# A change to a kernel

A Trainium2 kernel in Tile. Each change is traced through the code before it is run; then its result is given, and at the end why.

## The inputs

From the reference program:

~~~python
D_MODEL = 1024
BATCH = 1
SEQ = 256
DEPTH = 2
HEAD_DIM = 64
SB_HEADS = 8
MOBA_HEADS = 8
SB_WIDTH = SB_HEADS * HEAD_DIM
MOBA_WIDTH = MOBA_HEADS * HEAD_DIM
SB_Q_BLOCK = 128
MOBA_BLOCK = 256
MOBA_TOPK = 3
MOBA_Q_CHUNK = 128
ROPE_THETA = 500000.0
ROPE_DIM = HEAD_DIM // 4
D_FF = -(-8 * D_MODEL // (3 * 256)) * 256
DEEPNORM_ALPHA = (2 * DEPTH) ** 0.25
DEEPNORM_BETA = (8 * DEPTH) ** -0.25
LN_EPS = 1e-5
IN_COLS = 3 * SB_WIDTH + 3 * MOBA_WIDTH + 2 * D_MODEL
kernel_name = "hybrid_stickbreaking_moba_swiglu_deepnorm"
_drawn_inputs = setup_inputs
def setup_inputs(seed: int = 0) -> dict:
    key = jax.random.key(seed)
    ks = jax.random.split(key, 12)
    nrm = lambda k, shape, s: jax.random.normal(k, shape, jnp.float32) * s
    L = DEPTH
    return {
        "x": jax.random.normal(ks[0], (BATCH, SEQ, D_MODEL), jnp.float32),
        "w_in": nrm(ks[1], (L, D_MODEL, IN_COLS), D_MODEL ** -0.5),
        "w_branch_sb": nrm(ks[2], (L, SB_WIDTH, D_MODEL), SB_WIDTH ** -0.5),
        "w_branch_moba": nrm(ks[3], (L, MOBA_WIDTH, D_MODEL), MOBA_WIDTH ** -0.5),
        "w_out": nrm(ks[4], (L, D_MODEL, D_MODEL), D_MODEL ** -0.5 * DEEPNORM_BETA),
        "ln_mix_g": 1.0 + nrm(ks[5], (L, D_MODEL), 0.02),
        "ln_mix_b": nrm(ks[6], (L, D_MODEL), 0.02),
        "w_ffn_gate": nrm(ks[7], (L, D_MODEL, D_FF), D_MODEL ** -0.5),
        "w_ffn_up": nrm(ks[8], (L, D_MODEL, D_FF), D_MODEL ** -0.5),
        "w_ffn_down": nrm(ks[9], (L, D_FF, D_MODEL), D_FF ** -0.5 * DEEPNORM_BETA),
        "ln_ffn_g": 1.0 + nrm(ks[10], (L, D_MODEL), 0.02),
        "ln_ffn_b": nrm(ks[11], (L, D_MODEL), 0.02),
    }
def setup_inputs(seed=0):
    import zlib
    import numpy as np
    out = dict(_drawn_inputs(seed))
    spreads = {}
    factors = {}
    for name, (base, spread) in spreads.items():
        noise = np.random.default_rng([zlib.crc32(name.encode()), seed]).standard_normal(out[name].shape)
        drawn = base * np.exp(spread * noise) if base else spread * noise
        out[name] = __import__('jax').numpy.asarray(drawn.astype(out[name].dtype))
    for name, factor in factors.items():
        out[name] = (out[name] * factor).astype(out[name].dtype)
    return out
~~~

## The kernel

This version passes the check below. Parts that the changes do not touch are left out, as marked.

~~~python
from contextlib import ExitStack
import concourse.bass as bass
import concourse.tile as tile
from concourse import mybir
from concourse._compat import with_exitstack
F32 = mybir.dt.float32
F32R = mybir.dt.float32r
AF = mybir.ActivationFunctionType
OP = mybir.AluOpType
AX = mybir.AxisListType
PSUM = bass.MemoryType.PSUM
P = 128
DEPTH = 2
D = 1024
S = 256
KC = D // P
DH = 64
WIDTH = 512
NPAIR = 4
D_FF = 2816
NFC = D_FF // P
ROPE = 16
THETA = 500000.0
ALPHA = (2 * DEPTH) ** 0.25
EPS = 1e-5
NEG = -1e30
GCOLS = 1024
NG_LAYER = 122
DOWN = ((0, (4, 5), (6, 7), 1, (8, 9), 2, (10, 11), 3, (12, 13), 14, 15, 16, 17, 18, 19, 20, 21),
        (0, (4, 5), (6, 7), 1, (8, 9), 2, (10, 11), 3, (12, 13), 16, (14, 15), 17, 18, 19, 20, 21))
STEPS = [[e for d in down for e in
          ([("n", d)] if isinstance(d, int) else [("b", d[1]), ("a", d[0]), ("t", d[0]), ("u", d[0])])]
         for down in DOWN]
BASE = [sum(NG_LAYER - NFC + len(x) for x in STEPS[:l]) for l in range(DEPTH + 1)]
EARLY = [*range(8), 8, 14, 9, 15, 20, 24, 21, 25, *range(10, 14), *range(16, 20), 22, 23, *range(26, 40)]
NACT = 12
NWIDE = 2
NTOK_FC = 4
class Weave:
    def __init__(self):
        self.t = self.act_t = self.dve_t = self.pool_t = 0.0
        self.sides = []
        self.busy = False
    def act(self, e, n, f, *args, **kw):
        f(*args, **kw)
        self.act_t = max(self.act_t, e) + n / 1200.0 + ACT_FIXED
        return self.act_t + HOP
    def dve(self, e, n, f, *args, **kw):
        f(*args, **kw)
        self.dve_t = max(self.dve_t, e) + n / 960.0 + DVE_FIXED
        return self.dve_t + HOP
    def pool(self, e, f, *args, **kw):
        f(*args, **kw)
        self.pool_t = max(self.pool_t, e) + 0.3
        return self.pool_t + HOP
    def add(self, gen, due=0.0, last=False):
        side = [gen, due]
        self.sides.insert(len(self.sides) if last or not self.sides else len(self.sides) - 1, side)
        return side
    def _step(self, side):
        self.busy = True
        try:
            side[1] = next(side[0])
        except StopIteration:
            self.sides.remove(side)
        self.busy = False
    def tick(self):
        if self.busy:
            return
        for side in list(self.sides):
            while side in self.sides and side[1] <= self.t:
                self._step(side)
    def start(self, gen):
        side = self.add(gen)
        if not self.busy:
            self._step(side)
        return side
    def finish(self, sides):
        left = [s for s in sides if s in self.sides]
        while left:
            side = min(left, key=lambda s: s[1])
            self._step(side)
            left = [s for s in left if s in self.sides]
class WeightStream:
    def __init__(self, nc, pool, w, total, weave, rings):
        self.nc, self.pool, self.w, self.total, self.weave = nc, pool, w, total, weave
        self.loaded, self.split = 0, NWHOLE
        self.done = -1
        self.current = 0
        self.rings = rings
        self._lay()
        self.dma_t = 1.7
        self.raw, self.parts, self.there, self.ready, self.dma = {}, {}, {}, {}, {}
    def _lay(self):
        self.place, self.after, there, c = [], [], [], 0
# ... lines 96 to 108 left out
    def _pieces(self, g):
        if kind(g) == "a":
            return [slice(0, 512)]
        n = 2 if g < 4 else 1
        c = GCOLS // n
        return [slice(i * c, (i + 1) * c) for i in range(n)]
    def load(self, upto, between=lambda g, i: None):
        while self.loaded < self.total:
# ... lines 117 to 127 left out
            t = self.pool.tile([P, GCOLS], F32, tag="raw", name=f"raw{g}", bufs=NRAW)
# ... lines 129 to 135 left out
    def by_dma(self, g):
        l, r = where(g)
        return r < NG_LAYER - NFC and r in BY_DMA[l] or self.aside(g)
    def aside(self, g):
        l, r = where(g)
        r -= NG_LAYER - NFC
        return r >= 0 and STEPS[l][r][0] == "n" and STEPS[l][r][1] in ASIDE[l]
    def put_aside(self, l, places):
        for g, parts in zip(filter(self.aside, range(BASE[l], BASE[l + 1])), places):
            self.parts[g] = parts
            self.dma[g] = self.weave.add(self.dma_line(g), self.weave.t)
    def dma_line(self, g):
        nc, weave = self.nc, self.weave
        hi, lo = self.parts[g]
        nc.gpsimd.dma_start(hi, self.w[place(g)], max_dma_last_dim=4096)
        yield weave.t + DMA_HI
        if self.aside(g):
            e = weave.pool(weave.t, nc.gpsimd.tensor_scalar, lo, hi.bitcast(F32), -1.0, None, op0=OP.mult) + 2.7
        else:
            e = weave.act(weave.t, GCOLS, nc.scalar.mul, lo, hi.bitcast(F32), -1.0)
        yield e
        nc.gpsimd.dma_start(lo, self.w[place(g)], accum_op=OP.add, max_dma_last_dim=4096)
        self.ready[g] = weave.t + DMA_LO
    def line(self):
        nc, weave = self.nc, self.weave
# ... lines 161 to 203 left out
    def piece(self, g, i, e):
        if i == 0:
            self.parts[g] = tuple(ring[:, self.place[g]:self.place[g] + GCOLS] for ring in self.rings)
        (hi, lo), t, sl = self.parts[g], self.raw[g], self._pieces(g)[i]
        n = sl.stop - sl.start
        e = self.weave.act(e, n, self.nc.scalar.copy, hi[:, sl], t[:, sl])
        self.ready[g] = self.weave.dve(e, n, self.nc.vector.tensor_sub, lo[:, sl], t[:, sl], hi[:, sl].bitcast(F32))
        if sl.stop == GCOLS:
            self.raw.pop(g)
            self.split += 1
            self.load(g + 1 + NRAW)
    def used(self, g):
        self.done = max(self.done, g)
    def take(self, g):
        self.current = max(self.current, g)
        while self.split <= g:
            self.weave._step(self.side)
        while g in self.dma and g not in self.ready:
            self.weave._step(self.dma[g])
        self.weave.t = max(self.weave.t, self.ready[g])
        return self.parts[g]
LINES = 64
RING = 10 * GCOLS + LINES
NRAW = 6
NWHOLE = 1
START = (("x00", 4.4), ("x10", 5.4), ("x01", 6.4), ("w10", 6.4), ("w11", 7.4), ("x11", 7.4), ("w20", 8.2), ("x02", 9.0),
         ("w21", 9.7), ("x12", 10.3), ("w30", 11.0), ("w31", 11.7))
BY_DMA = ((18, 23, 28, 33, 38), (18, 23, 28, 33, 38))
ASIDE = ((), ())
X_AFTER = {(2, 0): (0, 2), (2, 1): (1, 2)}
NSPLIT = 10
HOLD = (8, 5)
FINE = 4
N_WARM = 8
LEAD = 2
DMA_HI = 6.0
DMA_LO = 6.5
BACKLOG = 0.37
HOP = 0.21
ACT_FIXED = 0.08
DVE_FIXED = 0.06
MARGIN = 0.29
LATE = 1.8
def place(g):
    l, r = where(g)
    if r >= NG_LAYER - NFC:
        r = NG_LAYER - NFC + STEPS[l][r - (NG_LAYER - NFC)][1]
    return l * NG_LAYER + (EARLY[r] if r < len(EARLY) else r)
def where(g):
    l = sum(g >= b for b in BASE[1:-1])
    return l, g - BASE[l]
def kind(g):
    l, r = where(g)
    return "n" if r < NG_LAYER - NFC else STEPS[l][r - (NG_LAYER - NFC)][0]
def shift(r):
    if 8 <= r < 16 or 24 <= r < 48 or 64 <= r < 100:
        return 16
    return 0
@with_exitstack
def hybrid_trunk_kernel(ctx: ExitStack, tc: tile.TileContext, w, xT_in, x_in, ln_in,
                        ident_in, mask_in, rope_in, out):
    nc = tc.nc
    big = ctx.enter_context(tc.tile_pool(name="big", bufs=1))
    wpool = ctx.enter_context(tc.tile_pool(name="wpool", bufs=1))
    acts = ctx.enter_context(tc.tile_pool(name="acts", bufs=NACT))
    const = ctx.enter_context(tc.tile_pool(name="const", bufs=1))
    work = ctx.enter_context(tc.tile_pool(name="work", bufs=1))
    small = ctx.enter_context(tc.tile_pool(name="small", bufs=2))
    psM = ctx.enter_context(tc.tile_pool(name="psM", bufs=2, space=PSUM))
    psC = ctx.enter_context(tc.tile_pool(name="psC", bufs=2, space=PSUM))
    psB = ctx.enter_context(tc.tile_pool(name="psB", bufs=2, space=PSUM))
    ctx.enter_context(tc.manual_schedule())
    def unit(name, shape, dt=F32):
        return acts.tile(shape, dt, tag="u4", name=name)
    def pair_tiles(name, shape):
        return tuple(unit(f"{name}_{n}", shape, F32R) for n in ("hi", "lo"))
    def small_work(name, shape):
        return work.tile(shape, F32, tag="T", name=name, bufs=3)
    def wide_work(name, dt=F32):
        return work.tile([P, 2, 2, 384], dt, tag="A", name=name, bufs=NWIDE)
    def bankM(name, shape):
        return psM.tile(shape, F32, tag="M", name=name)
    def bankC(name, shape):
        held.append(weave.t)
        return psC.tile(shape, F32, tag="C", name=name)
    taken, held = [False], [0.0, 0.0]
    def turnC(n=1):
        while max(held[-2:][:n]) > weave.t:
            yield weave.t + 0.1
    def holdC(n=1):
        held[-n:] = [1e9] * n
        return range(len(held) - n, len(held))
    def freeC(own, e):
        for i in own:
            held[i] = e
    def banksB(name):
        return psB.tile([P, 2, 512], F32, tag="B", name=name)
    def turnB():
        while taken[0]:
            yield weave.t + 0.1
        taken[0] = True
    few = big.tile([P, 32], F32, name="few")
    zero, mhalf = few[:, 0:1], few[:, 1:2]
    xT_hi = big.tile([P, KC, S], F32R, name="xT_hi")
    xT_lo = big.tile([P, KC, S], F32R, name="xT_lo")
    xs = [big.tile([P, D], F32, name=f"x{t}") for t in range(2)]
    whi = big.tile([P, RING], F32R, name="whi")
    rope = big.tile([P, 2, 2, ROPE], F32, name="rope")
    wlo = big.tile([P, RING], F32R, name="wlo")
    weave = Weave()
    ws = WeightStream(nc, wpool, w, BASE[-1], weave, (whi, wlo))
    act, dve, pool = weave.act, weave.dve, weave.pool
    xT_raw = [unit(f"xT_raw{t}", [P, KC, P]) for t in range(2)]
    ident = const.tile([P, P], F32, name="ident")
    ends = const.tile([P, 384], F32, name="ends")
    mask = const.tile([P, 2, P], F32, name="mask")
    warm = small.tile([P, 1], F32, tag="nmu", name="warm")
    nc.gpsimd.memset(ends, 0.0)
    nc.gpsimd.memset(ends[:, P - 1::2 * P], 1.0)
    nc.vector.memset(zero, 0.0)
    nc.vector.memset(mhalf, -0.5)
    busy = bankC("busy", [P, P])
    for i in range(N_WARM):
        nc.tensor.matmul(busy, zero.to_broadcast([P, P]), zero.to_broadcast([P, P]), start=True, stop=True)
    def load_xT(t, ks, queue):
        queue.dma_start(xT_raw[t][:, ks, :], xT_in[:, t, ks, :])
    def split_xT(t, ks, e):
        n = (ks.stop - ks.start) * P
        hi = xT_hi[:, ks, t * P:(t + 1) * P]
        e = act(e, n, nc.scalar.copy, hi, xT_raw[t][:, ks, :])
        dve(e, n, nc.vector.tensor_sub, xT_lo[:, ks, t * P:(t + 1) * P], xT_raw[t][:, ks, :], hi.bitcast(F32))
    kcs = [slice(0, 2), slice(2, 4), slice(4, 8)]
    ws.side = weave.add(ws.line(), last=True)
    for t, k in ((0, 0), (1, 0), (0, 1), (1, 1)):
        load_xT(t, kcs[k], nc.scalar)
    nc.scalar.activation(warm, zero, AF.Sigmoid)
    def between(g, i):
        if (g, i) in X_AFTER:
            t, k = X_AFTER[g, i]
            load_xT(t, kcs[k], nc.sync)
    ws.load(4, between)
    for (kind, a, b), e in START:
        if kind == "x":
            split_xT(int(a), kcs[int(b)], e)
        else:
            ws.piece(int(a), int(b), e)
    weave.t = 4.5
    def late_loads():
        nc.sync.dma_start(ident, ident_in)
        nc.sync.dma_start(rope, rope_in)
        nc.sync.dma_start(mask, mask_in)
        yield 60.0
        for t in range(2):
            nc.sync.dma_start(xs[t], x_in[t * P:(t + 1) * P, :])
    weave.add(late_loads(), 12.0)
    def mm(o, a, b, start, stop):
        nc.tensor.matmul(o, a, b, start=start, stop=stop)
        n = 1
        for d in b.shape[1:]:
            n *= d
        weave.t += (max(n, 256) / 2400.0 + 0.002) * a.shape[0] / P
    def mm3(o, s_hi, s_lo, m_hi, m_lo, start, stop):
        mm(o, s_hi, m_hi, start, False)
        mm(o, s_hi, m_lo, False, False)
        mm(o, s_lo, m_hi, False, stop)
        weave.tick()
    def transpose(o, a):
        nc.tensor.transpose(o, a, ident)
        weave.t += 0.11
    def pe_after(e):
        weave.t = max(weave.t, e)
    def pe_done():
        return weave.t + HOP
    def split_line(hi, lo, src, n, e):
        e = act(e, n, nc.scalar.copy, hi, src)
        yield e
        return dve(e, n, nc.vector.tensor_sub, lo, src, hi.bitcast(F32))
    def split_to(hi, lo, src, n):
        return weave.start(split_line(hi, lo, src, n, pe_done()))
    def whole(o, g, t, first):
        raw = ws.raw[g].rearrange("p (k c) -> p k c", k=2)
        for k in range(2):
            nc.tensor.matmul(o, xT_raw[t][:, 2 * g + k, :], raw[:, k, :], start=first and k == 0, stop=False)
            weave.t += 4 * WIDTH / 2400.0
            weave.tick()
    def tok_major(o, g, t, first, last, k0):
        if g < NWHOLE:
            return whole(o, g, t, first)
        hi, lo = ws.take(g)
        hi = hi.rearrange("p (k c) -> p k c", k=2)
        lo = lo.rearrange("p (k c) -> p k c", k=2)
        for k in range(2):
            ts = slice(t * P, (t + 1) * P)
            mm3(o, xT_hi[:, k0 + k, ts], xT_lo[:, k0 + k, ts], hi[:, k, :], lo[:, k, :],
                first and k == 0, last and k == 1)
    def both_tokens(name, g0, put):
        acc = [banksB(f"{name}{t}")[:, 0, :] if g0 == 4 else bankM(f"{name}{t}", [P, WIDTH]) for t in range(2)]
        order = ((0, 0), (1, 0), (0, 1), (1, 1), (0, 2), (1, 2), (0, 3)) if g0 <= 4 else \
            ((0, 0), (0, 1), (0, 2), (1, 0), (1, 1), (0, 3), (1, 2))
        for t, k in order + ((1, 3),):
            tok_major(acc[t], g0 + k, t, k == 0, k == 3, 2 * k)
            if t == 1:
                ws.used(g0 + k)
            if k == 3:
                put(t, acc[t])
    def feat_major(o, g):
        hi, lo = ws.take(g)
        hi = hi.rearrange("p (k c) -> p k c", k=KC)
        lo = lo.rearrange("p (k c) -> p k c", k=KC)
        for k in range(KC):
            mm3(o, hi[:, k, :], lo[:, k, :], xT_hi[:, k, :], xT_lo[:, k, :], k == 0, k == KC - 1)
        ws.used(g)
    def token_out(o, g, t, s_hi, s_lo, first, last):
        hi, lo = ws.take(g)
        ts = slice(t * P, (t + 1) * P)
        for c0, ps in o:
            cs = slice(c0, c0 + ps.shape[-1])
            mm3(ps, s_hi[:, ts], s_lo[:, ts], hi[:, cs], lo[:, cs], first, last)
    ROWS = [slice(h * DH, (h + 1) * DH) for h in range(2)]
    def scaled_line(hi, lo, src, n, c, e):
        e = act(e, n, nc.scalar.activation, hi, src, AF.Copy, scale=c)
        yield e
        return dve(e, n, nc.vector.scalar_tensor_tensor, lo, src, c, hi.bitcast(F32), op0=OP.mult, op1=OP.subtract)
    def rope_line(name, ps, t, put):
        tmp = small_work(f"{name}_tok{t}", [P, 8, DH])
        e = act(pe_done(), WIDTH, nc.scalar.copy, tmp, ps.rearrange("p (h d) -> p h d", d=DH))
        yield e
        half = ROPE // 2
        a = small.tile([P, 8, ROPE], F32, tag="ra", name=f"{name}_ra{t}", bufs=1)
        b = small.tile([P, 8, ROPE], F32, tag="rb", name=f"{name}_rb{t}", bufs=1)
        cc = rope[:, t, 0, None, :].to_broadcast([P, 8, ROPE])
        s0 = rope[:, t, 1, None, :half].to_broadcast([P, 8, half])
        s1 = rope[:, t, 1, None, half:].to_broadcast([P, 8, half])
        mul = nc.vector.tensor_mul
        dve(e, P, mul, a, tmp[:, :, :ROPE], cc)
        dve(e, P // 2, mul, b[:, :, :half], tmp[:, :, half:ROPE], s0)
        dve(e, P // 2, mul, b[:, :, half:], tmp[:, :, :half], s1)
        e = dve(e, 2 * P, nc.vector.tensor_add, tmp[:, :, :ROPE], a, b)
        yield e + MARGIN + (LATE if name == "l0qmb" else 0.0)
        yield from turnC()
        tp = bankC(f"{name}_tp{t}", [P, NPAIR, P])
        own = holdC()
        flat = tmp.rearrange("p h d -> p (h d)")
        pe_after(e)
        for p in range(NPAIR):
            transpose(tp[:, p, :], flat[:, p * P:(p + 1) * P])
        yield pe_done()
        e = yield from put(tp, slice(t * P, (t + 1) * P), pe_done())
        freeC(own, e)
    PARTS = ((0, P), (P, 384))
    def scores(name, q, k, m, p0):
        ss = [banksB(f"{name}_s{j}") for j in range(2)]
        for j, s in enumerate(ss):
            for qs, ks in ((slice(0, P), slice(0, P)), (slice(P, S), slice(0, S))):
                for n, (a, b) in enumerate(((0, 0), (0, 1), (1, 0))):
                    for h, r in enumerate(ROWS):
                        mm(s[:, h, qs.start:qs.start + ks.stop], q[a][r, p0 + j, qs], k[b][r, p0 + j, ks],
                           n == 0, n == 2)
        e = pe_done()
        yield e
        ends_ = []
        for s in ss:
            diag = s.rearrange("p h (a c) -> p h a c", c=256)[:, :, :, :P]
            ends_.append(dve(e, 512, nc.vector.tensor_add, diag, diag,
                             mask[:, m, None, None, :].to_broadcast([P, 2, 2, P])))
        return ss, ends_
    def weighted(name, d, wts, v, oT, es, due=None):
        yield max(es) + MARGIN
        pTs = [banksB(f"{name}_pT{j}") for j in range(2)]
        pe_after(max(es))
        for pT, wt in zip(pTs, wts):
            for h in range(2):
                for c in range(3):
                    cs = slice(c * P, (c + 1) * P)
                    transpose(pT[:, h, cs], wt[:, h, cs])
        e = pe_done()
        yield e
        for j in range(2):
            parts = work.tile([P, 2, 6, P], F32R, tag="A", name=f"{name}_p{j}", bufs=NWIDE)
            e = yield from split_line(parts[:, :, ::2], parts[:, :, 1::2],
                                      pTs[j][:, :, :384].rearrange("p h (a c) -> p h a c", c=P), 768, e)
            if j == 1:
                taken[0] = False
            weave.start(product_line(f"{name}_o{j}", 2 * d + j, parts, v, oT, e, due))
    def product_line(name, p, parts, v, oT, e, due):
        yield e + MARGIN
        while due is not None and len(due) < 2:
            yield weave.t + 0.1
        yield from turnC(2)
        pe_after(e)
        os = [bankC(f"{name}{h}", [P, 2, 2, P]) for h in range(2)]
        own = holdC(2)
        for h, o in enumerate(os):
            o = o.rearrange("p a n c -> p (a n c)")
            va, vb = (x[:, 2 * p + h].rearrange("p a c -> p (a c)") for x in v)
            mm(o, va, parts[:, h, :4].rearrange("p a c -> p (a c)"), True, False)
            mm(o[:, S:], vb, parts[:, h, 4:].rearrange("p a c -> p (a c)"), False, True)
        e = pe_done()
        yield e
        if not oT:
            oT.extend(pair_tiles(name[:4] + "o", [P, NPAIR, S]))
        low = small_work(f"{name}_low", [P, 2, 2, P])
        both = small_work(f"{name}_both", [P, 2, P])
        for h, o in enumerate(os):
            e = act(e, S, nc.scalar.copy, low[:DH, h], o[DH:, :, 0, :])
        yield e
        for h, o in enumerate(os):
            dve(e, S, nc.vector.tensor_add, low[:DH, h], o[:DH, :, 1, :], low[:DH, h])
        for h, o in enumerate(os):
            e = dve(e, S, nc.vector.tensor_add, both[ROWS[h]], o[:DH, :, 0, :], low[:DH, h])
        freeC(own, e)
        yield e
        both = both.rearrange("p a c -> p (a c)")
        yield from split_line(oT[0][:, p, :], oT[1][:, p, :], both, S, e)
    def sb_line(name, d, q, q_there, ps, v, oT, done):
        k = work.tile([P, 2, 2, S], F32R, tag="sbk", name=f"{name}k")
        k = [k[:, n] for n in range(2)]
        e = yield from split_line(*k, ps, WIDTH, pe_done())
        e = max(e, q_there[0])
        yield e + MARGIN
        yield from turnB()
        pe_after(e)
        ss, es = yield from scores(name, q, k, 0, 0)
        ws_, fs = [], []
        for s, e in zip(ss, es):
            yield e
            two = wide_work(f"{name}_kb{len(ws_)}")
            keep, beta = two[:, 0], two[:, 1]
            e1 = act(e, 768, nc.scalar.activation, keep, s[:, :, :384], AF.Sigmoid, scale=-1.0)
            e2 = act(e, 768, nc.scalar.activation, beta, s[:, :, :384], AF.Sigmoid)
            e1 = weave.pool(e1, nc.gpsimd.memset, keep[:, :, P - 1::2 * P], 0.0)
            ws_.append((keep, beta))
            fs.append((e1, e2))
        done.append(name)
        es = []
        for (keep, beta), (e1, e2) in zip(ws_, fs):
            yield e1
            for h in range(2):
                back = keep[:, h, ::-1]
                dve(e1, 2 * 384, nc.vector.tensor_tensor_scan, back, back, ends[:, ::-1], 1.0, OP.mult, OP.add)
            w, nxt = (x.rearrange("p h c -> p (h c)") for x in (beta, keep))
            es.append(dve(e2, 768, nc.vector.tensor_mul, w[:, :767], w[:, :767], nxt[:, 1:]))
        yield from weighted(name, d, [beta for _, beta in ws_], v, oT, es)
    def mb_line(name, d, q, k, v, oT, before, done, scored):
        while len(before) < 2:
            yield weave.t + 0.1
        while len(scored) < d:
            yield weave.t + 0.1
        yield from turnB()
        scored.append(name)
        ss, es = yield from scores(name, q, k, 1, 2 * d)
        work_, fs = [], []
        for s, e in zip(ss, es):
            nmax = small.tile([P, 2, 2], F32, tag="nmax", name=f"{name}_nmax{len(fs)}")
            for n, (a, b) in enumerate(PARTS):
                e = dve(e, 2 * (b - a), nc.vector.tensor_reduce, nmax[:, :, n], s[:, :, a:b],
                        axis=AX.X, op=OP.max, negate=True)
            work_.append((s, nmax))
            fs.append(e)
        exs, es = [], []
        for (s, nmax), e in zip(work_, fs):
            yield e
            ssum = small.tile([P, 2, 2], F32, tag="ssum", name=f"{name}_ssum{len(es)}")
            ex = wide_work(f"{name}_e{len(es)}")[:, 0]
            for h in range(2):
                for n, (a, b) in enumerate(PARTS):
                    e = act(e, b - a + 300, nc.scalar.activation, ex[:, h, a:b], s[:, h, a:b], AF.Exp,
                            bias=nmax[:, h, n:n + 1], accum_out=ssum[:, h, n:n + 1])
            exs.append((ex, ssum))
            es.append(e)
        done.append(name)
        fs = []
        for (ex, ssum), e in zip(exs, es):
            yield e
            rec = small.tile([P, 2, 2], F32, tag="rec", name=f"{name}_rec{len(fs)}")
            e = dve(e, 32, nc.vector.reciprocal, rec, ssum)
            for n, (a, b) in enumerate(PARTS):
                e = dve(e, 2 * (b - a), nc.vector.tensor_mul, ex[:, :, a:b], ex[:, :, a:b],
                        rec[:, :, n:n + 1].to_broadcast([P, 2, b - a]))
            fs.append(e)
        yield from weighted(name, d, [ex for ex, _ in exs], v, oT, fs, scored)
    halves = [slice(h * 512, (h + 1) * 512) for h in range(2)]
    def residual(e, x, cs, ps, sum_out=None, scale=ALPHA, op=OP.add):
        return dve(e, cs.stop - cs.start, nc.vector.scalar_tensor_tensor, x[:, cs], x[:, cs], scale, ps,
                   op0=OP.mult, op1=op, accum_out=sum_out)
    def scale_shift(e, x, cols, sub, op, scale, g, b, e_scale, between=lambda: None):
        for c in cols:
            dve(e, c.stop - c.start, nc.vector.scalar_tensor_tensor, x[:, c], x[:, c], sub, g[:, c],
                op0=op, op1=OP.mult)
        between()
        for c in cols:
            e = dve(e_scale, c.stop - c.start, nc.vector.scalar_tensor_tensor, x[:, c], x[:, c], scale,
                    b[:, c], op0=OP.mult, op1=OP.add)
            yield c, e
    def norm_line(name, t, junk, gb, scale=ALPHA):
        x = xs[t]
        st = small.tile([P, 2], F32, tag="st", name=f"{name}_st{t}")
        nmu = small.tile([P, 1], F32, tag="nmu", name=f"{name}_nmu{t}")
        ve = small.tile([P, 1], F32, tag="ve", name=f"{name}_ve{t}")
# ... lines 603 to 610 left out
        ends = [e for _, e in scale_shift(e, x, halves, nmu, OP.add, ve, *gb, e2)]
# ... lines 612 to 626 left out
    def last_first(name, junk, gb):
        x = xs[0]
        st = small.tile([P, 2], F32, tag="st", name=f"{name}_st0")
        nmu = small.tile([P, 1], F32, tag="nmu", name=f"{name}_nmu0")
        ve = small.tile([P, 1], F32, tag="ve", name=f"{name}_ve0")
# ... lines 632 to 643 left out
        def rest(c):
            dve(e2, 512, nc.vector.scalar_tensor_tensor, y[:, c], y[:, c], ve, b[:, c], op0=OP.mult, op1=OP.add)
            nc.sync.dma_start(out[:P, c], y[:, c])
        return rest
    def last_second(name, banks, gb, down, first_rest):
        x = xs[1]
        st = small.tile([P, 3, 6], F32, tag="bn", name=f"{name}_bn1", bufs=1)
        mv = small.tile([P, 2], F32, tag="mv", name=f"{name}_mv1", bufs=1)
        ve = small.tile([P, 1], F32, tag="ve", name=f"{name}_ve1")
# ... lines 653 to 655 left out
        down([(0, first)])
        residual(pe_done(), x, cols[0], first, scale=1.0)
        dve(0.0, 512, nc.vector.bn_stats, st[:, 0, :], x[:, cols[0]])
        first_rest(halves[0])
        down([(512, second)], NFC - HOLD[-1], NFC - FINE, last=False)
        down([(512, second[:, :256])], NFC - FINE)
        residual(pe_done(), x, cols[1], second[:, :256], scale=1.0)
        dve(0.0, 256, nc.vector.bn_stats, st[:, 1, :], x[:, cols[1]])
        residual(pe_done(), x, cols[2], second[:, 256:], scale=1.0)
        down([(768, rest)], NFC - FINE, first=True)
        dve(pe_done(), 256, nc.vector.tensor_add, x[:, cols[2]], x[:, cols[2]], rest)
        e = dve(0.0, 256, nc.vector.bn_stats, st[:, 2, :], x[:, cols[2]])
        e = dve(e, 16, nc.vector.bn_aggr, mv, st[:, :len(cols), :])
        e2 = pool(e, nc.gpsimd.tensor_scalar, ve, mv[:, 1:2], EPS, None, op0=OP.add)
        e2 = pool(e2, nc.gpsimd.tensor_tensor, ve, ve, mhalf, op=OP.pow)
        for c, _ in scale_shift(e, x, cols, mv[:, 0:1], OP.subtract, ve, *gb, e2, lambda: first_rest(halves[1])):
            nc.sync.dma_start(out[P:, c], x[:, c])
    def v_parts(name):
        return [unit(f"{name}{t}", [P, 2 * NPAIR, 2, DH], F32R) for t in range(2)]
    def split_v(v, ps):
        split_to(v[:, :, 0, :], v[:, :, 1, :], ps.rearrange("p (h c) -> p h c", c=DH), WIDTH)
    def load_gb(l, i):
        tiles = []
        for j in range(2):
            tiles.append(unit(f"ln{l}{i}{j}", [P, D]))
        def late():
            for j, a in enumerate(tiles):
                nc.sync.dma_start(a, ln_in[4 * l + 2 * i + j].partition_broadcast(P))
        return tiles, late
    norms = []
    for l in range(DEPTH):
        G = BASE[l]
        L = f"l{l}"
        v_sb = v_parts(L + "vsb")
        q_mb = pair_tiles(f"{L}qmb", [P, NPAIR, S])
        def put_qmb(tp, ts, e):
            return scaled_line(*(q[:, :, ts] for q in q_mb), tp, WIDTH, 0.125, e)
        ropes = []
        def put_v(t, ps):
            split_v(v_sb[t], ps)
        def put_q(t, ps):
            ropes.append(weave.start(rope_line(L + "qmb", ps, t, put_qmb)))
        if l == 0:
            both_tokens(f"{L}pv", G, put_v)
            both_tokens(f"{L}pq", G + 4, put_q)
        else:
            for t in range(2):
                weave.finish(norms[:t + 1])
                pe_after(xT_ready[t])
                for j, put in enumerate((put_v, put_q)):
                    ps = bankM(f"{L}pvq{j}{t}", [P, WIDTH])
                    for i in range(4):
                        g = G + 4 * j + i
                        tok_major(ps, g, t, i == 0, i == 3, 2 * i)
                        if t == 1:
                            ws.used(g)
                    put(t, ps)
        sides, sigmoids, exps, gates, waiting = [], [], [], [], []
        o_sb, o_mb, scored = [], [], []
        def sb_pairs(d, g):
            q = work.tile([P, 2, 2, S], F32R, tag="sbq", name=f"{L}sbq{d}")
            q, there = [q[:, n] for n in range(2)], [0.0]
            def q_line(ps):
                there[0] = 1e9
                there[0] = yield from scaled_line(*q, ps, WIDTH, 0.125, pe_done())
            for n, name in enumerate("qk"):
                ps = bankM(f"{L}p{name}{d}", [P, 2, S])
                for j in range(2):
                    feat_major(ps[:, j, :], g + 2 * n + j)
                if n == 0:
                    first = weave.start(q_line(ps))
            weave.finish([first])
            sides.append(weave.start(sb_line(f"{L}sb{d}", d, q, there, ps, v_sb, o_sb, sigmoids)))
        def gate(c, g):
            if c % 2 == 0:
                gates.append(unit(f"{L}gate{c // 2}", [P, 2, 2, S]))
            ps = bankM(f"{L}pg{c}", [P, 2, S])
            for b in range(2):
                feat_major(ps[:, b, :], g + b)
            dst = gates[c // 2][:, c % 2]
            if len(exps) == 2:
                act(pe_done(), 512, nc.scalar.activation, dst, ps, AF.Sigmoid)
            else:
                act(pe_done(), 512, nc.scalar.copy, dst, ps)
                waiting.append(dst)
        sb_pairs(0, G + 8)
        sb_pairs(1, G + 12)
        k_mb = pair_tiles(f"{L}kmb", [P, NPAIR, S])
        def put_kmb(tp, ts, e):
            return split_line(*(k[:, :, ts] for k in k_mb), tp, WIDTH, e)
        both_tokens(f"{L}pk", G + 16, lambda t, ps: ropes.append(weave.start(rope_line(L + "kmb", ps, t, put_kmb))))
        v_mb = v_parts(L + "vmb")
        both_tokens(f"{L}pu", G + 20, lambda t, ps: split_v(v_mb[t], ps))
        gate(0, G + 24)
        weave.finish(ropes)
        for d in range(2):
            sides.append(weave.add(mb_line(f"{L}mb{d}", d, q_mb, k_mb, v_mb, o_mb, sigmoids, exps, scored)))
        for c in range(1, KC):
            gate(c, G + 24 + 2 * c)
        weave.finish(sides)
        for dst in waiting:
            act(0.0, 512, nc.scalar.activation, dst, dst, AF.Sigmoid)
        gb, late = load_gb(l, 0)
        m_t = [pair_tiles(f"{L}m{i}", [P, 4, S]) for i in range(2)]
        def m_parts(c):
            return m_t[c // 4][0][:, c % 4, :], m_t[c // 4][1][:, c % 4, :]
        for c in range(KC):
            g = G + 40 + c
            hi, lo = ws.take(g)
            hi = hi.rearrange("p (b k n) -> p b k n", b=2, k=4)
            lo = lo.rearrange("p (b k n) -> p b k n", b=2, k=4)
            ps = bankM(f"{L}pb{c}", [P, 2, S])
            for b, o in enumerate((o_sb, o_mb)):
                for k in range(4):
                    mm3(ps[:, b, :], hi[:, b, k, :], lo[:, b, k, :],
                        o[0][:, k, :], o[1][:, k, :], k == 0, k == 3)
            ws.used(g)
            mt = small_work(f"{L}mt{c}", [P, 2, S])
            dve(pe_done(), 512, nc.vector.tensor_mul, mt, gates[c // 2][:, c % 2], ps)
            e = dve(0.0, S, nc.vector.tensor_add, mt[:, 0, :], mt[:, 0, :], mt[:, 1, :])
            weave.add(split_line(*m_parts(c), mt[:, 0, :], S, e), e)
            if c == 3:
                late()
        norms = []
        for t in range(2):
            acc = banksB(f"{L}pw{t}")
            for c in range(KC):
                token_out([(512 * h, acc[:, h, :]) for h in range(2)], G + 48 + c, t, *m_parts(c), c == 0, c == KC - 1)
                if t == 1:
                    ws.used(G + 48 + c)
            norms.append(weave.start(norm_line(f"{L}a", t, acc, gb)))
        h_t = [pair_tiles(f"{L}h{i}", [P, 4, S]) for i in range((NFC + 3) // 4)]
        def h_parts(c):
            return h_t[c // 4][0][:, c % 4, :], h_t[c // 4][1][:, c % 4, :]
        def h_line(name, ps, j, t):
            sg = small_work(name, [P, 256])
            e = act(pe_done(), 256, nc.scalar.activation, sg, ps[:, :256], AF.Sigmoid)
            yield e
            dve(e, 256, nc.vector.tensor_mul, sg, sg, ps[:, :256])
            e = dve(e, 256, nc.vector.tensor_mul, sg, sg, ps[:, 256:])
            yield e + MARGIN
            tp = bankC(name + "T", [P, 2, P])
            pe_after(e)
            for i in range(2):
                transpose(tp[:, i, :], sg[:, i * P:(i + 1) * P])
            ts = slice(t * P, (t + 1) * P)
            e = pe_done()
            yield e
            yield from split_line(h_t[0][0][:, 2 * j:2 * j + 2, ts], h_t[0][1][:, 2 * j:2 * j + 2, ts], tp, 256, e)
# ... lines 805 to 807 left out
        def sums_line(i, e):
# ... lines 809 to 816 left out
            elif i < 4:
                both = work.tile([P, 2, 2, S], F32R, tag=("sbq", "sbk")[i - 2],
# ... lines 819 to 848 left out
        sides = []
# ... lines 850 to 870 left out
        banks = [[(512 * h, a[:, h, :]) for h in range(2)] for a in acc]
# ... lines 872 to 881 left out
        def into(o, s_hi, s_lo, m_hi, m_lo, last=False):
            mm3(o, s_hi, s_lo, m_hi, m_lo, not any(o is b for b in begun), last)
            begun.append(o)
        def chunk(part, g, c, t, first=None, last=False):
            hi, lo = ws.take(g)
            ts = slice(t * P, (t + 1) * P)
            s_hi, s_lo = h_parts(c)
            for c0, ps in part:
                cs = slice(c0, c0 + ps.shape[-1])
                if first is None:
                    into(ps, s_hi[:, ts], s_lo[:, ts], hi[:, cs], lo[:, cs])
                else:
                    mm3(ps, s_hi[:, ts], s_lo[:, ts], hi[:, cs], lo[:, cs], first, last)
# ... lines 895 to 948 left out
            def down(part, c0=NFC - HOLD[l], c1=NFC, first=False, last=True, t=t):
                for c in range(c0, c1):
                    chunk(part, g + c - NFC + HOLD[l], DOWN[l][c - NFC], t, first and c == c0, last and c == NFC - 1)
                    if t == 1:
                        ws.used(g + c - NFC + HOLD[l])
                weave.finish([combine])
# ... lines 955 to 965 left out
    def blk(wt, k0, nk, c0, n):
        return wt[k0 * P:(k0 + nk) * P, c0:c0 + n].reshape(nk, P, n).transpose(1, 0, 2)
# ... lines 968 to 973 left out
    qk = [[blk(w_in, 0, KC, c0 + p * P, P) for c0 in (0, 512)] for p in range(NPAIR)]
    k_mb, v_mb = ([blk(w_in, 2 * i, 2, c0, 512) for i in range(4)] for c0 in (2048, 2560))
# ... lines 976 to 995 left out
    mb = np.where(i[None, :] <= i[:, None], f(0), f(NEG)).astype(f)
# ... lines 997 to 999 left out
    cos, sin = np.cos(ang), np.sin(ang)
    rope = np.stack([np.concatenate([cos, cos], 1), np.concatenate([-sin, sin], 1)], axis=1)
    rope = rope.reshape(2, P, 2, ROPE).transpose(1, 0, 2, 3)
    return ident, mask, rope.astype(f)
_OUTS = [((1, S, D), "float32")]
def kernel(**inputs):
# ... lines 1006 to 1012 left out
    ident, mask, rope = _constants()
# ... lines 1014 to 1023 left out
    for name, v in named.items():
        v = _np.ascontiguousarray(v)
        arrays[f"in_{name}_dram"] = v
        args.append(nc.dram_tensor(f"in_{name}_dram", v.shape, _mybir.dt.from_np(v.dtype), kind="ExternalInput").ap())
    outs = []
    for i, (shape, dtype) in enumerate(_OUTS):
        dt = _mybir.dt.from_np(_np.dtype(dtype))
        outs.append(nc.dram_tensor(f"out_{i}_dram", shape, dt, kind="ExternalOutput").ap())
# ... lines 1032 to 1036 left out
~~~

## The check

Each version is built for the chip and then run in the instruction-level simulator with its race detector on. The run must end, and the outputs must be finite and agree with the reference within bounds. A version can fail by a data race, a semaphore race, a deadlock, NaN or inf, wrong values, a read of memory that it has not written, or a refusal by the build. The simulator fills memory that was never written with NaN and refuses most reads of bytes that still belong to an earlier tile. Tile gives a tile its slot at its first write; tiles of one tag take their slots in the order in which the code first writes them, while other ready work may be reordered; a deadlock over slots is found when the kernel is built. The race detector takes semaphore waits and drains, with what follows from them, as order. Queue order serves between TensorE's matmuls and transposes, except in the row-tile case below; on another engine it does not order a compute instruction's write after an earlier compute instruction's read, whatever the distance. It also counts as data races, when nothing orders them, two engines on one PSUM bank and 32-partition quadrant, reads included; two matmuls from different row tiles of one tiling mode into one bank and quadrant; and two Pool instructions in which different Q7 cores both read or both write the same 16 partitions, the cores being counted from each operand's start partition. A wait on an engine's compute instruction covers its earlier compute instructions. Most reads of SBUF or PSUM bytes last written under another tensor's name are refused, padding included.

## Change 1, to the kernel above

~~~diff
--- before.py
+++ after.py
@@ -5,6 +5,7 @@
 from concourse._compat import with_exitstack
 F32 = mybir.dt.float32
 F32R = mybir.dt.float32r
+BF16 = mybir.dt.bfloat16
 AF = mybir.ActivationFunctionType
 OP = mybir.AluOpType
 AX = mybir.AxisListType
@@ -32,10 +33,12 @@
           ([("n", d)] if isinstance(d, int) else [("b", d[1]), ("a", d[0]), ("t", d[0]), ("u", d[0])])]
          for down in DOWN]
 BASE = [sum(NG_LAYER - NFC + len(x) for x in STEPS[:l]) for l in range(DEPTH + 1)]
-EARLY = [*range(8), 8, 14, 9, 15, 20, 24, 21, 25, *range(10, 14), *range(16, 20), 22, 23, *range(26, 40)]
+EARLY = [*range(4), *range(16, 20), 8, 14, 9, 15, *range(4, 8), 20, 24, 21, 25, *range(10, 14), 22, 23,
+         *range(26, 40)]
 NACT = 12
 NWIDE = 2
 NTOK_FC = 4
+TURNED = DH + ROPE
 class Weave:
     def __init__(self):
         self.t = self.act_t = self.dve_t = self.pool_t = 0.0
@@ -238,6 +241,7 @@
 LEAD = 2
 DMA_HI = 6.0
 DMA_LO = 6.5
+DMA_TURN = 4.2
 BACKLOG = 0.37
 HOP = 0.21
 ACT_FIXED = 0.08
@@ -256,7 +260,7 @@
     l, r = where(g)
     return "n" if r < NG_LAYER - NFC else STEPS[l][r - (NG_LAYER - NFC)][0]
 def shift(r):
-    if 8 <= r < 16 or 24 <= r < 48 or 64 <= r < 100:
+    if 8 <= r < 48 or 64 <= r < 100:
         return 16
     return 0
 @with_exitstack
@@ -315,7 +319,8 @@
     act, dve, pool = weave.act, weave.dve, weave.pool
     xT_raw = [unit(f"xT_raw{t}", [P, KC, P]) for t in range(2)]
     ident = const.tile([P, P], F32, name="ident")
-    ends = const.tile([P, 384], F32, name="ends")
+    ends = const.tile([P, 384], BF16, name="ends")
+    turn = const.tile([P, 2, S], F32, name="turn")
     mask = const.tile([P, 2, P], F32, name="mask")
     warm = small.tile([P, 1], F32, tag="nmu", name="warm")
     nc.gpsimd.memset(ends, 0.0)
@@ -424,32 +429,42 @@
         e = act(e, n, nc.scalar.activation, hi, src, AF.Copy, scale=c)
         yield e
         return dve(e, n, nc.vector.scalar_tensor_tensor, lo, src, c, hi.bitcast(F32), op0=OP.mult, op1=OP.subtract)
-    def rope_line(name, ps, t, put):
-        tmp = small_work(f"{name}_tok{t}", [P, 8, DH])
-        e = act(pe_done(), WIDTH, nc.scalar.copy, tmp, ps.rearrange("p (h d) -> p h d", d=DH))
+    def turn_tables():
+        tab = small_work("tab", [P, 2, 2, P])
+        nc.gpsimd.memset(tab[:, 0], 1.0)
+        nc.gpsimd.memset(tab[:, 1], 0.0)
+        for n in range(2):
+            for t in range(2):
+                nc.gpsimd.tensor_copy(tab[:, n, t].rearrange("p (h d) -> p h d", d=DH)[:, :, :ROPE],
+                                      rope[:, t, n, None, :].to_broadcast([P, 2, ROPE]))
+        yield weave.t + 3.0
+        yield from turnC()
+        tp = bankC("turn_tp", [P, 2, 2, P])
+        own = holdC()
+        for n in range(2):
+            for t in range(2):
+                transpose(tp[:, n, t], tab[:, n, t])
+        e = act(pe_done(), 512, nc.scalar.copy, turn, tp.rearrange("p n t c -> p n (t c)"))
+        freeC(own, e)
+    def rope_line(name, ps, raw, dst, c, there, key):
+        other = dst[:, 0].bitcast(F32)
+        e = act(pe_done(), WIDTH, nc.scalar.activation, raw, ps, AF.Copy, scale=c)
         yield e
         half = ROPE // 2
-        a = small.tile([P, 8, ROPE], F32, tag="ra", name=f"{name}_ra{t}", bufs=1)
-        b = small.tile([P, 8, ROPE], F32, tag="rb", name=f"{name}_rb{t}", bufs=1)
-        cc = rope[:, t, 0, None, :].to_broadcast([P, 8, ROPE])
-        s0 = rope[:, t, 1, None, :half].to_broadcast([P, 8, half])
-        s1 = rope[:, t, 1, None, half:].to_broadcast([P, 8, half])
-        mul = nc.vector.tensor_mul
-        dve(e, P, mul, a, tmp[:, :, :ROPE], cc)
-        dve(e, P // 2, mul, b[:, :, :half], tmp[:, :, half:ROPE], s0)
-        dve(e, P // 2, mul, b[:, :, half:], tmp[:, :, :half], s1)
-        e = dve(e, 2 * P, nc.vector.tensor_add, tmp[:, :, :ROPE], a, b)
-        yield e + MARGIN + (LATE if name == "l0qmb" else 0.0)
+        for o, i, n in ((0, half, half), (half, 0, half), (ROPE, ROPE + half, DH - half), (TURNED - half, DH, half)):
+            nc.sync.dma_start(other[o:o + n], raw[i:i + n])
+        yield weave.t + DMA_TURN
+        e = weave.t
         yield from turnC()
-        tp = bankC(f"{name}_tp{t}", [P, NPAIR, P])
+        t2 = bankC(f"{name}_t2", [P, 2, S])
         own = holdC()
-        flat = tmp.rearrange("p h d -> p (h d)")
-        pe_after(e)
-        for p in range(NPAIR):
-            transpose(tp[:, p, :], flat[:, p * P:(p + 1) * P])
-        yield pe_done()
-        e = yield from put(tp, slice(t * P, (t + 1) * P), pe_done())
+        cos, sin = (turn[:TURNED, n, None, :].to_broadcast([TURNED, 2, S]) for n in range(2))
+        dve(e, WIDTH, nc.vector.tensor_mul, t2[:TURNED], other[:TURNED], sin)
+        dve(e, WIDTH, nc.vector.tensor_mul, raw[:TURNED], raw[:TURNED], cos)
+        e = dve(e, WIDTH, nc.vector.tensor_add, raw[:TURNED], raw[:TURNED], t2[:TURNED])
         freeC(own, e)
+        yield e
+        there[key] = yield from split_line(dst[:, 0], dst[:, 1], raw, WIDTH, e)
     PARTS = ((0, P), (P, 384))
     def scores(name, q, k, m, p0):
         ss = [banksB(f"{name}_s{j}") for j in range(2)]
@@ -467,6 +482,7 @@
             ends_.append(dve(e, 512, nc.vector.tensor_add, diag, diag,
                              mask[:, m, None, None, :].to_broadcast([P, 2, 2, P])))
         return ss, ends_
+    products = []
     def weighted(name, d, wts, v, oT, es, due=None):
         yield max(es) + MARGIN
         pTs = [banksB(f"{name}_pT{j}") for j in range(2)]
@@ -484,7 +500,7 @@
                                       pTs[j][:, :, :384].rearrange("p h (a c) -> p h a c", c=P), 768, e)
             if j == 1:
                 taken[0] = False
-            weave.start(product_line(f"{name}_o{j}", 2 * d + j, parts, v, oT, e, due))
+            products.append(weave.start(product_line(f"{name}_o{j}", 2 * d + j, parts, v, oT, e, due)))
     def product_line(name, p, parts, v, oT, e, due):
         yield e + MARGIN
         while due is not None and len(due) < 2:
@@ -544,14 +560,15 @@
             w, nxt = (x.rearrange("p h c -> p (h c)") for x in (beta, keep))
             es.append(dve(e2, 768, nc.vector.tensor_mul, w[:, :767], w[:, :767], nxt[:, 1:]))
         yield from weighted(name, d, [beta for _, beta in ws_], v, oT, es)
-    def mb_line(name, d, q, k, v, oT, before, done, scored):
-        while len(before) < 2:
+    def mb_line(name, d, q, k, there, v, oT, before, done, scored):
+        while len(before) < 2 or len(scored) < d or not {("q", d), ("k", d)} <= there.keys():
             yield weave.t + 0.1
-        while len(scored) < d:
-            yield weave.t + 0.1
+        e = max(there["q", d], there["k", d])
+        yield e + MARGIN
         yield from turnB()
         scored.append(name)
-        ss, es = yield from scores(name, q, k, 1, 2 * d)
+        pe_after(e)
+        ss, es = yield from scores(name, q, k, 1, 0)
         work_, fs = [], []
         for s, e in zip(ss, es):
             nmax = small.tile([P, 2, 2], F32, tag="nmax", name=f"{name}_nmax{len(fs)}")
@@ -686,24 +703,20 @@
     for l in range(DEPTH):
         G = BASE[l]
         L = f"l{l}"
-        v_sb = v_parts(L + "vsb")
-        q_mb = pair_tiles(f"{L}qmb", [P, NPAIR, S])
-        def put_qmb(tp, ts, e):
-            return scaled_line(*(q[:, :, ts] for q in q_mb), tp, WIDTH, 0.125, e)
-        ropes = []
+        v_sb, v_mb = v_parts(L + "vsb"), v_parts(L + "vmb")
         def put_v(t, ps):
             split_v(v_sb[t], ps)
-        def put_q(t, ps):
-            ropes.append(weave.start(rope_line(L + "qmb", ps, t, put_qmb)))
+        def put_u(t, ps):
+            split_v(v_mb[t], ps)
         if l == 0:
             both_tokens(f"{L}pv", G, put_v)
-            both_tokens(f"{L}pq", G + 4, put_q)
+            both_tokens(f"{L}pu", G + 4, put_u)
         else:
             for t in range(2):
                 weave.finish(norms[:t + 1])
                 pe_after(xT_ready[t])
-                for j, put in enumerate((put_v, put_q)):
-                    ps = bankM(f"{L}pvq{j}{t}", [P, WIDTH])
+                for j, put in enumerate((put_v, put_u)):
+                    ps = bankM(f"{L}pvu{j}{t}", [P, WIDTH])
                     for i in range(4):
                         g = G + 4 * j + i
                         tok_major(ps, g, t, i == 0, i == 3, 2 * i)
@@ -738,18 +751,32 @@
             else:
                 act(pe_done(), 512, nc.scalar.copy, dst, ps)
                 waiting.append(dst)
+        if l == 0:
+            weave.add(turn_tables(), weave.t)
+        qk, there = {}, {}
+        def turned(name, c, g):
+            banks = [bankM(f"{L}p{name}mb{d}", [P, 2, S]) for d in range(2)]
+            raw = unit(f"{L}{name}mb_raw", [P, 2, 2, S])
+            for i in range(4):
+                hi, lo = (x.rearrange("p (k c) -> p k c", k=2) for x in ws.take(g + i))
+                for p in range(NPAIR):
+                    ps, cs = banks[p // 2], slice(p * P, (p + 1) * P)
+                    for k in range(2):
+                        mm3(ps[:, p % 2, :], hi[:, k, cs], lo[:, k, cs], xT_hi[:, 2 * i + k, :], xT_lo[:, 2 * i + k, :],
+                            i == 0 and k == 0 and p % 2 == 0, i == 3 and k == 1 and p % 2 == 1)
+                    if i == 3 and p % 2 == 1:
+                        d = p // 2
+                        qk[name, d] = unit(f"{L}{name}mb{d}", [P, 2, 2, S], F32R)
+                        weave.start(rope_line(f"{L}{name}mb{d}", ps, raw[:, d], qk[name, d], c, there, (name, d)))
+                ws.used(g + i)
         sb_pairs(0, G + 8)
-        sb_pairs(1, G + 12)
-        k_mb = pair_tiles(f"{L}kmb", [P, NPAIR, S])
-        def put_kmb(tp, ts, e):
-            return split_line(*(k[:, :, ts] for k in k_mb), tp, WIDTH, e)
-        both_tokens(f"{L}pk", G + 16, lambda t, ps: ropes.append(weave.start(rope_line(L + "kmb", ps, t, put_kmb))))
-        v_mb = v_parts(L + "vmb")
-        both_tokens(f"{L}pu", G + 20, lambda t, ps: split_v(v_mb[t], ps))
+        turned("q", 0.125, G + 12)
+        sb_pairs(1, G + 16)
+        turned("k", 1.0, G + 20)
+        for d in range(2):
+            q, k = ([qk[name, d][:, n] for n in range(2)] for name in "qk")
+            sides.append(weave.add(mb_line(f"{L}mb{d}", d, q, k, there, v_mb, o_mb, sigmoids, exps, scored)))
         gate(0, G + 24)
-        weave.finish(ropes)
-        for d in range(2):
-            sides.append(weave.add(mb_line(f"{L}mb{d}", d, q_mb, k_mb, v_mb, o_mb, sigmoids, exps, scored)))
         for c in range(1, KC):
             gate(c, G + 24 + 2 * c)
         weave.finish(sides)
@@ -759,17 +786,23 @@
         m_t = [pair_tiles(f"{L}m{i}", [P, 4, S]) for i in range(2)]
         def m_parts(c):
             return m_t[c // 4][0][:, c % 4, :], m_t[c // 4][1][:, c % 4, :]
+        pb = {}
+        def branch(c, b):
+            hi, lo = (x.rearrange("p (b k n) -> p b k n", b=2, k=4) for x in ws.take(G + 40 + c))
+            if b == 0:
+                pb[c] = bankM(f"{L}pb{c}", [P, 2, S])
+            o = (o_sb, o_mb)[b]
+            for k in range(4):
+                mm3(pb[c][:, b, :], hi[:, b, k, :], lo[:, b, k, :], o[0][:, k, :], o[1][:, k, :], k == 0, k == 3)
+        for c in range(2):
+            branch(c, 0)
+        weave.finish(products)
         for c in range(KC):
-            g = G + 40 + c
-            hi, lo = ws.take(g)
-            hi = hi.rearrange("p (b k n) -> p b k n", b=2, k=4)
-            lo = lo.rearrange("p (b k n) -> p b k n", b=2, k=4)
-            ps = bankM(f"{L}pb{c}", [P, 2, S])
-            for b, o in enumerate((o_sb, o_mb)):
-                for k in range(4):
-                    mm3(ps[:, b, :], hi[:, b, k, :], lo[:, b, k, :],
-                        o[0][:, k, :], o[1][:, k, :], k == 0, k == 3)
-            ws.used(g)
+            if c > 1:
+                branch(c, 0)
+            branch(c, 1)
+            ws.used(G + 40 + c)
+            ps = pb[c]
             mt = small_work(f"{L}mt{c}", [P, 2, S])
             dve(pe_done(), 512, nc.vector.tensor_mul, mt, gates[c // 2][:, c % 2], ps)
             e = dve(0.0, S, nc.vector.tensor_add, mt[:, 0, :], mt[:, 0, :], mt[:, 1, :])
~~~

### Trace

1. The hunks in order.
- `BF16` is added as a name.
- `EARLY` changes the stream order of weight granules; `TURNED = DH + ROPE` = 80.
- `DMA_TURN` is a timing constant.
- `shift` returns 16 for r in 16..23 too.
- `ends` becomes bf16; new const tile `turn` [128, 2, 256] fp32.
- New `turn_tables` (tag "T" tile `tab`, bank C `turn_tp`, writes `turn`); `rope_line` rewritten: copy into `raw`, four SBUF-to-SBUF DMAs into `other`, bank C `t2`, split into `dst`.
- `products` collects the product lines.
- `mb_line` waits on `there`, scores with p0 = 0.
- `v_mb` is projected at G+4; `q_mb`, `k_mb` pair tiles go.
- `turned` projects q and k feature-major into two M banks; new "u4" tiles `raw`, `qk`.
- `branch` issues the b = 0 matmuls of c = 0, 1 early.

2. Granule order. Old positions: 4..7 held granules 4..7 (MoBA q), 16..19 held 10..13 (MoBA k), 20..23 held 16..19 (MoBA v), 12..15 held 20, 24, 21, 25. New `EARLY`: positions 4..7 = 16..19 (v, `put_u`), 8..11 = 8, 14, 9, 15 (`sb_pairs(0, G+8)`), 12..15 = 4..7 (`turned("q")`), 16..19 = 20, 24, 21, 25 (`sb_pairs(1, G+16)`), 20..23 = 10..13 (`turned("k")`). The count is 4+4+4+4+4+4+2+14 = 40. All calls match. `_lay`, which uses `shift`, is left out.

3. Accumulation flags in `turned`. Each bank [128, 2, 256] fp32 is 2 KiB. At i = 0, k = 0, p = 0 has start True and clears the bits of bank 0; p = 1 has start False, finds its columns 256..511 clear and overwrites. The Trainium skill, PSUM — Partial Sum Buffer, names this idiom: the first flag only on the first matmul in the bank, with disjoint columns. p = 2, 3 repeat it in bank 1. Middle trips accumulate; at i = 3, p = 1 and p = 3 stop. `hi[:, k, cs]` is 128 features of two heads, so partitions 0..63 and 64..127 match `ROWS`.

4. DMA ranges in `rope_line`, half = 8, as (o, i, n):
- (0, 8, 8): other[0:8] ← raw[8:16]
- (8, 0, 8): other[8:16] ← raw[0:8]
- (16, 24, 56): other[16:72] ← raw[24:80]; so other[64:72] ← raw[72:80]
- (72, 64, 8): other[72:80] ← raw[64:72]
The union is partitions 0..79, exactly `other[:TURNED]`, so the first `tensor_mul` reads nothing unwritten. Rows 16..63 are finite and meet sin = 0. Row f < 8 gives raw[f]·cos − raw[f+8]·sin, rows 8..15 give raw[f]·cos + raw[f−8]·sin; rows 64..79 repeat it for the second head. This equals the old arithmetic. `raw[:, d]` was fully written by the `activation` on all 128 partitions.

5. Legality of these operands. `other = dst[:, 0].bitcast(F32)`. The Trainium skill, DMA: Bandwidth & Descriptors, says a float32r destination always casts and casting needs the GpSimd queue. Here both access patterns are fp32, so the `nc.sync` copy is plain. Whether the build objects to an fp32 DMA write into a tile later read as float32r, the Trainium skill does not say; the bytes the matmuls read are rewritten by `split_line` under the F32R view on all 128 partitions. The DVE ops start every operand at partition 0, take at most one PSUM input (`t2`), and write fp32 to PSUM.

6. `turn_tables`. `tab[:, 0]` = 1, `tab[:, 1]` = 0, then columns 0..15 and 64..79 receive `rope[:, t, n]`. All Pool operands start at partition 0 with 128 partitions, so each core keeps its own 16. Is `rope` loaded first? `late_loads` is due at 12.0; `turn_tables` is added after both `both_tokens`, where `whole` alone adds 4 × 0.853 and 14 `tok_major` calls add about 1.29 each, from 4.5: beyond 25. `ident` loads in the same step. Is `turn` written before its first read in code order? The table needs 3.0 plus `turnC`; `sb_pairs(0)` takes 4 × 24 × 0.109 ≈ 10 before `turned("q")` starts. Earlier `held` entries are small, so the copy into `turn` is traced first.

7. Slots of tag "u4", 12 buffers, 4 KiB each ([128, 2, 2, 256] fp32 fits). Layer 0, live set by first write: v_sb ×2, v_mb ×2 (4; `xT_raw` are released after the start). `turned("q")`: raw, q0, q1 (7). `o_sb` pair from the first product (9). `turned("k")`: raw_k, k0, k1 (12 with raw_q, 11 once raw_q's splits finish). `gate(0)` writes gate0; raw_k frees after its rope lines; v_sb frees after the sb1 products, whose inputs need no new "u4" slot since `oT` already exists. Then v_mb 2, qk 4, o_sb 2 = 8, plus four gates = 12 at the worst, with `o_mb` needing 2.

8. Can `o_mb` starve? `product_line` waits for `len(due) == 2`; `scored.append` precedes `scores`, whose matmuls are traced in that same step, before any `o_mb` write. q0, k0, q1, k1 are released after those score matmuls. Gate2 is first written at c = 4, gate3 at c = 6. If gate3 needs a slot while v_sb are freed and 8 + 3 = 11 are live, one is free. Should v_sb still be held, sb1's products are traced near the start of the gates, since mb0 takes `turnB` only after sb1's `weighted` releases it. After the scores four slots come back for `o_mb`. At the end: o_sb 2, o_mb 2, gates 4, v_mb 2 = 10; `m_t[0]` takes 2, v_mb frees after the products, and the ln tiles at c = 3 and `m_t[1]` at c = 4 find slots from v_mb and finished gates, as 8 + 2 + 2 = 12 with gate0 and gate1 released by c = 3.

9. Banks. Tag M has 2 slots: both `turned` banks are read once by the ACT copy at i = 3, then freed for `sb_pairs(1)`; the previous k bank was read by `sb_line`'s split. Bank C `t2` is touched by DVE only and is released by the third op. Its first write waits on the DMAs, which wait on the ACT copy and a "u4" slot counted in step 7.

10. `branch`. Order: pb0 b=0, pb1 b=0, then pb0 b=1. The start flag at b = 1 clears bits only after the b = 0 group of that bank is complete; data stays. Is `o_sb` fully traced before `branch(0, 0)`? The sb products have `due` None and ticked through eight gates (about 40 time units), while mb lines held C only afterwards. `weave.finish(products)` traces all `o_mb` writes before `branch(c, 1)`; products use C banks, not the two held M slots. Taking granule G+41 before `used(G+40)` holds two ring places of ten.

11. `ends` holds 0 and 1, exact in bf16; 768 B saved, 2048 B added for `turn`, 1 KiB of `ra`/`rb` removed: net about +256 B per partition. The removed `weave.finish(ropes)` is replaced by the `there` keys in `mb_line`.

12. No printed line yields a certain fault. The riskiest new access is the read of `other[:TURNED]`, closed by the four DMA ranges covering 0..79. Remaining possibilities, in order: a build objection to the bitcast DMA or bf16 scan operand, then a slot cycle on the full "u4" tag. The forecast is a pass.

Verdict before the run: it passes the check (chance of passing: 62 in 100).

### Result

The version passed the check. It also gave the right result on a Trainium2 chip.

## Why change 1 passed

A near version read memory that it had not written, or went out of bounds:

~~~text
RuntimeError: Attempt to read data for sbuf tensor l0mbo_hi_1452 (id: 109) accessed memory that's potentially conflicting with
  - l0kmb_raw_827 (line 281, id: 75)
~~~

From that version to this one (the hunks that bear on the fault; 3 others are left out):

~~~diff
--- before.py
+++ after.py
@@ -483,4 +483,5 @@
                              mask[:, m, None, None, :].to_broadcast([P, 2, 2, P])))
         return ss, ends_
+    products = []
     def weighted(name, d, wts, v, oT, es, due=None):
         yield max(es) + MARGIN
@@ -500,5 +501,5 @@
             if j == 1:
                 taken[0] = False
-            weave.start(product_line(f"{name}_o{j}", 2 * d + j, parts, v, oT, e, due))
+            products.append(weave.start(product_line(f"{name}_o{j}", 2 * d + j, parts, v, oT, e, due)))
     def product_line(name, p, parts, v, oT, e, due):
         yield e + MARGIN
@@ -785,15 +787,21 @@
         def m_parts(c):
             return m_t[c // 4][0][:, c % 4, :], m_t[c // 4][1][:, c % 4, :]
+        pb = {}
+        def branch(c, b):
+            hi, lo = (x.rearrange("p (b k n) -> p b k n", b=2, k=4) for x in ws.take(G + 40 + c))
+            if b == 0:
+                pb[c] = bankM(f"{L}pb{c}", [P, 2, S])
+            o = (o_sb, o_mb)[b]
+            for k in range(4):
+                mm3(pb[c][:, b, :], hi[:, b, k, :], lo[:, b, k, :], o[0][:, k, :], o[1][:, k, :], k == 0, k == 3)
+        for c in range(2):
+            branch(c, 0)
+        weave.finish(products)
         for c in range(KC):
-            g = G + 40 + c
-            hi, lo = ws.take(g)
-            hi = hi.rearrange("p (b k n) -> p b k n", b=2, k=4)
-            lo = lo.rearrange("p (b k n) -> p b k n", b=2, k=4)
-            ps = bankM(f"{L}pb{c}", [P, 2, S])
-            for b, o in enumerate((o_sb, o_mb)):
-                for k in range(4):
-                    mm3(ps[:, b, :], hi[:, b, k, :], lo[:, b, k, :],
-                        o[0][:, k, :], o[1][:, k, :], k == 0, k == 3)
-            ws.used(g)
+            if c > 1:
+                branch(c, 0)
+            branch(c, 1)
+            ws.used(G + 40 + c)
+            ps = pb[c]
             mt = small_work(f"{L}mt{c}", [P, 2, S])
             dve(pe_done(), 512, nc.vector.tensor_mul, mt, gates[c // 2][:, c % 2], ps)
~~~

The weakest place is the read of `o_mb` in `branch(c, 1)`. Its writer is the last line of `product_line`, `split_line(oT[0][:, p, :], oT[1][:, p, :], both, S, e)`. `weighted` starts that generator as a side of its own, so `weave.finish(sides)` ends the `mb_line` generators but not their four product lines. A read traced before its write has no writer to depend on, and the check refuses bytes that still belong to an earlier tile; this rule comes from the code and the message.

Here `products.append(weave.start(product_line(...)))` records every product line, and `weave.finish(products)` traces them to the end before the first `branch(c, 1)`.

The near version had neither line. Its loop read `o[0][:, k, :]` of `o_mb` directly. The message fits: `l0mbo_hi` is `name[:4] + "o"` plus `_hi`, and its "u4" slot still held bytes of `l0kmb_raw`. The message names neither the reader nor the pair; likely a branch matmul read a late p whose split was not yet traced.

The kernel before the change had the same unguarded loop. Only the `Weave` clock likely protected it: `weave.tick()` in `mm3` had stepped the product lines through in time. The same clock still guards the early reads of `o_sb` in `branch(0, 0)` and `branch(1, 0)`.

The trace in hindsight. Step 10 decided it: "`weave.finish(products)` traces all `o_mb` writes before `branch(c, 1)`". Step 12 ranked the read of `other[:TURNED]` as riskiest, while the near run points at the `o_mb` read. The pass settles the doubts of steps 5 and 12: the build accepts the bitcast DMA and the bf16 `ends`, and the 12 "u4" slots form no cycle; the chip run gave the right result. Steps 6, 8 and the `o_sb` part of step 10 rested on estimates of the `Weave` clock. Step 2 left `shift` open with `_lay` unprinted, and the ring claim in step 10 rested on left-out lines.

To carry over. When a change moves generator lines that interleave their tracing by a modelled clock, check for each consumer that every generator writing its input, including those started inside another generator, has traced its writes before the first read is traced; an explicit line such as `weave.finish(products)` makes that certain.
